# A change to a kernel

A Trainium2 kernel in Tile. Each change is traced through the code before it is run; then its result is given, and at the end why.

## The inputs

From the reference program:

~~~python
D_MODEL = 2048
BATCH = 1
SEQ = 256
DEPTH = 1
DILATED_GROUPS = ((128, 1), (512, 4), (2048, 16))
N_ATTN_GROUPS = len(DILATED_GROUPS)
HEADS_PER_GROUP = 4
HEAD_DIM = 128
N_ATTN_HEADS = N_ATTN_GROUPS * HEADS_PER_GROUP
QKV_W = N_ATTN_HEADS * HEAD_DIM
ATTN_OUT = HEADS_PER_GROUP * HEAD_DIM
REL_BUCKETS = 32
REL_MAX_DIST = 2048
D_INNER = 2 * D_MODEL
SSM_HEAD_DIM = 64
SSM_HEADS = D_INNER // SSM_HEAD_DIM
SSM_GROUPS = 8
HEADS_PER_SSM_GROUP = SSM_HEADS // SSM_GROUPS
D_STATE = 128
CONV_K = 4
CHUNK = 128
CONV_DIM = D_INNER + 2 * SSM_GROUPS * D_STATE
D_FF = ((8 * D_MODEL // 3 + 255) // 256) * 256
SPLITS = (QKV_W, QKV_W, QKV_W, D_INNER, CONV_DIM, SSM_HEADS, D_MODEL, D_MODEL)
N_IN = sum(SPLITS)
EPS = 1e-6
kernel_name = "hybrid_dilated_attn_ssd_gated_block"
_drawn_inputs = setup_inputs
def setup_inputs(seed: int = 0) -> dict:
    key = jax.random.key(seed)
    ks = jax.random.split(key, 24)
    f32 = jnp.float32
    def nrm(k, shape, s):
        return jax.random.normal(k, shape, f32) * s
    dt0 = jnp.exp(jax.random.uniform(ks[10], (DEPTH, SSM_HEADS), f32)
                  * (math.log(0.1) - math.log(0.001)) + math.log(0.001))
    return {
        "x": nrm(ks[0], (BATCH, SEQ, D_MODEL), 1.0),
        "c": nrm(ks[1], (BATCH, D_MODEL), 1.0),
        "rel_bias": nrm(ks[2], (REL_BUCKETS, N_ATTN_HEADS), 0.5),
        "norm1_w": 1.0 + nrm(ks[3], (DEPTH, D_MODEL), 0.05),
        "norm2_w": 1.0 + nrm(ks[4], (DEPTH, D_MODEL), 0.05),
        "w_mod": nrm(ks[5], (DEPTH, D_MODEL, 6 * D_MODEL), D_MODEL ** -0.5),
        "b_mod": nrm(ks[6], (DEPTH, 6 * D_MODEL), 0.01),
        "w_in": nrm(ks[7], (DEPTH, D_MODEL, N_IN), D_MODEL ** -0.5),
        "conv_w": nrm(ks[8], (DEPTH, CONV_K, CONV_DIM), CONV_K ** -0.5),
        "conv_b": nrm(ks[9], (DEPTH, CONV_DIM), 0.01),
        "dt_bias": dt0 + jnp.log(-jnp.expm1(-dt0)),
        "a_log": jnp.log(jax.random.uniform(ks[11], (DEPTH, SSM_HEADS), f32, 1.0, 16.0)),
        "d_skip": 1.0 + nrm(ks[12], (DEPTH, SSM_HEADS), 0.1),
        "ssm_norm_w": 1.0 + nrm(ks[13], (DEPTH, D_INNER), 0.05),
        "w_attn_proj": nrm(ks[14], (DEPTH, ATTN_OUT, D_MODEL), ATTN_OUT ** -0.5),
        "w_ssm_proj": nrm(ks[15], (DEPTH, D_INNER, D_MODEL), D_INNER ** -0.5),
        "w_out": nrm(ks[16], (DEPTH, D_MODEL, D_MODEL), D_MODEL ** -0.5),
        "w_ffn_in": nrm(ks[17], (DEPTH, D_MODEL, 2 * D_FF), D_MODEL ** -0.5),
        "w_ffn_out": nrm(ks[18], (DEPTH, D_FF, D_MODEL), D_FF ** -0.5),
        "final_norm_w": 1.0 + nrm(ks[19], (D_MODEL,), 0.05),
    }
def setup_inputs(seed=0):
    import zlib
    import numpy as np
    out = dict(_drawn_inputs(seed))
    spreads = {}
    factors = {'b_mod': 3.679, 'conv_b': 8.0, 'd_skip': 4.319, 'ssm_norm_w': 3.217}
    for name, (base, spread) in spreads.items():
        noise = np.random.default_rng([zlib.crc32(name.encode()), seed]).standard_normal(out[name].shape)
        drawn = base * np.exp(spread * noise) if base else spread * noise
        out[name] = __import__('jax').numpy.asarray(drawn.astype(out[name].dtype))
    for name, factor in factors.items():
        out[name] = (out[name] * factor).astype(out[name].dtype)
    return out
~~~

## The kernel

This version passes the check below. Parts that the changes do not touch are left out, as marked.

~~~python
import math
from contextlib import ExitStack
import numpy as np
import concourse.bass as bass
import concourse.tile as tile
from concourse import mybir
from concourse._compat import with_exitstack
F32 = mybir.dt.float32
FR = mybir.dt.float32r
AF = mybir.ActivationFunctionType
OP = mybir.AluOpType
AX = mybir.AxisListType
P = 128
D = 2048
S = 256
KT = D // P
DFF = 5632
DI = 4096
NH = 64
EPS = 1e-6
DILATIONS = (1, 4, 16)
REL_BUCKETS = 32
REL_MAX_DIST = 2048
NEG = -1.0e30
Q0, K0, V0, Z0, XS0, B0, C0, DT0, GA0, GS0 = (
    0, 1536, 3072, 4608, 8704, 12800, 13824, 14848, 14912, 16960)
NDIST = 384
def bucket_onehot():
    exact = REL_BUCKETS // 2
    oh = np.zeros((REL_BUCKETS + 1, len(DILATIONS), NDIST), np.float32)
    for g, dil in enumerate(DILATIONS):
        for i in range(NDIST):
# ... lines 33 to 44 left out
            oh[b, g, i] = 1.0
    return oh
class Stream:
    def __init__(self, emit_load, emit_split, emit_products):
        self.load, self.split, self.products = emit_load, emit_split, emit_products
        self.queue, self.tasks, self.it, self.credit = [], [], 0, 0.0
    def spawn(self, gen):
        t = {"gen": gen, "last": (-1, ""), "next": None, "banks": 0}
        self.tasks.append(t)
        self._advance(t, "")
        return t
    def _advance(self, t, kind):
        t["last"] = (self.it, kind)
        t["next"] = next(t["gen"], None)
        if t["next"] is None:
            self.tasks.remove(t)
    def finish(self, t):
        while t["next"] is not None:
            self._advance(t, t["next"][0])
    def vector_steps(self):
        for t in list(self.tasks):
            if t["next"] is None:
                continue
            kind, cost = t["next"][:2]
            if kind == "D" and t["last"][0] < self.it and self.credit > 0:
                self.credit -= cost
                t["banks"] = 0
                self._advance(t, "D")
    def tensor_steps(self):
        for t in list(self.tasks):
            if t["next"] is None or t["next"][0] != "P":
                continue
            banks = t["next"][1]
            if sum(o["banks"] for o in self.tasks) + banks > 3:
                continue
            if t["last"][0] < self.it or t["next"][2:]:
                t["banks"] += banks
                self._advance(t, "P")
                self.credit += 0.8
    def add(self, chunk):
        self.queue.append(chunk)
    def run(self, budget, until=0):
        while len(self.queue) > until:
            cur = self.queue.pop(0)
            if "parts" not in cur:
                cur["parts"] = self.split(cur)
            if cur["before"]:
                cur["before"]()
            if self.queue and "parts" not in self.queue[0]:
                self.queue[0]["parts"] = self.split(self.queue[0])
            self.it += 1
            self.credit = min(self.credit + budget * cur["time"] - cur["evac"], 3.0)
            self.vector_steps()
            self.products(cur)
            self.tensor_steps()
            if cur["after"]:
                cur["after"]()
# ... lines 102 to 107 left out
):
# ... lines 109 to 111 left out
     w_attn_proj, w_ssm_proj, w_out, w_ffn_in, w_ffn_out) = (
# ... lines 113 to 115 left out
    const = ctx.enter_context(tc.tile_pool(name="const", bufs=1))
    wraw = ctx.enter_context(tc.tile_pool(name="wraw", bufs=3))
    wsp = ctx.enter_context(tc.tile_pool(name="wsp", bufs=4))
    slots = ctx.enter_context(tc.tile_pool(name="slots", bufs=31))
    tmp = ctx.enter_context(tc.tile_pool(name="tmp", bufs=5))
    small = ctx.enter_context(tc.tile_pool(name="small", bufs=1))
    modp = ctx.enter_context(tc.tile_pool(name="modp", bufs=1))
    psA = ctx.enter_context(tc.tile_pool(name="psA", bufs=5, space=bass.MemoryType.PSUM))
    psB = ctx.enter_context(tc.tile_pool(name="psB", bufs=3, space=bass.MemoryType.PSUM))
    dram = ctx.enter_context(tc.tile_pool(name="dram", bufs=1, space=bass.MemoryType.DRAM))
    ctx.enter_context(tc.manual_schedule())
    uid = [0]
    def nm(s):
        uid[0] += 1
        return f"{s}{uid[0]}"
    def s4(a, b, dt=F32):
        return slots.tile([P, a, b], dt, tag="s", name=nm("s"), padded_shape=[P, a, 1024 // a])
    def t1(w=S):
        return tmp.tile([P, w], F32, tag="t", name=nm("t"), padded_shape=[P, S])
    def t2(w=512):
        return tmp.tile([P, w], F32, tag="w", bufs=3, name=nm("w"), padded_shape=[P, 512])
    def acc():
        return psA.tile([P, 512], F32, tag="a", name=nm("pa"))
    def misc():
        return psB.tile([P, 512], F32, tag="b", name=nm("pb"))
    V, A_, PE = nc.vector, nc.scalar, nc.tensor
    def flat(t):
        return t.rearrange("p a b -> p (a b)")
    ones = const.tile([P, P], F32, name="ones")
    ident = const.tile([P, P], F32, name="ident")
    flip = const.tile([P, P], F32, name="flip")
    triu = const.tile([P, P], F32, name="triu")
    later = const.tile([P, P], F32, name="later")
    epsb = const.tile([P, 1], F32, name="epsb")
    def rows(ap):
        return ap.rearrange("(r p) -> r p", p=P) if len(ap.shape) == 1 else ap.rearrange(
            "j (r p) -> (j r) p", p=P)
    def row_tile(eng, parts):
        r = t1(P)
        o = 0
        for ap, k in parts:
            eng.dma_start(r[o:o + k, :], rows(ap))
            o += k
        return r, o
    def columns(rt, name):
        r, n = rt
        ps = misc()
        PE.transpose(ps[:, :n], r[:n, :], ident[:n, :n])
        t = const.tile([P, n], F32, name=name)
        V.tensor_copy(t, ps[:, :n])
        return t
    r0 = row_tile(nc.sync, [(c, 16), (norm1_w, 16), (b_mod, 96)])
    xt = []
    for ci in range(2):
# ... lines 170 to 179 left out
    cs = const.tile([P, KT], F32, name="cs")
    ch = small.tile([P, KT], F32, name="ch")
    th = small.tile([P, KT], F32, name="th")
    V.tensor_scalar(ch, cT, 0.5, None, op0=OP.mult)
    A_.activation(th, ch, AF.Tanh)
    V.scalar_tensor_tensor(cs, th, 1.0, ch, op0=OP.add, op1=OP.mult)
# ... lines 186 to 191 left out
    def mod_load(sec, cb, kc):
        ws = []
        c0 = sec * D + cb * 512
        for i in range(2):
            w = s4(2, 512)
            r0 = kc * 512 + i * S
            nc.sync.dma_start(w, w_mod[r0:r0 + S, c0:c0 + 512].rearrange("(k p) n -> p k n", p=P))
            ws.append(w)
        return [ws[0][:, 0, :], ws[0][:, 1, :], ws[1][:, 0, :], ws[1][:, 1, :]]
    def mod_load1(sec, cb, kc):
        w = wraw.tile([P, 4, 512], F32, tag="raw", name=nm("wm"))
        c0 = sec * D + cb * 512
        nc.sync.dma_start(w, w_mod[kc * 512:(kc + 1) * 512, c0:c0 + 512].rearrange(
            "(k p) n -> p k n", p=P))
        return [w[:, k, :] for k in range(4)]
    def mod_block(ws, kc, a, kts=None):
        for k in range(4):
            kk = kts[k] if kts else kc * 4 + k
            d = a[:, kk % 2, :]
            if kc == 0 and k < 2:
                V.tensor_scalar(d, ws[k], cs[:, kk:kk + 1], None, op0=OP.mult)
            else:
                V.scalar_tensor_tensor(d, ws[k], cs[:, kk:kk + 1], d, op0=OP.mult, op1=OP.add)
    def mod_sum(a, sec, cb, dst):
        ps = misc()
        for j in range(4):
            for i in range(2):
                PE.matmul(ps[:, j:j + 1], a[:, i, j * P:(j + 1) * P], ones[:, 0:1],
                          start=(i == 0), stop=(i == 1))
        o = cb * 4
        return ps, dst[:, o:o + 4], bmT[:, sec * 16 + o:sec * 16 + o + 4]
    mods = {}
    for name in ("sh1", "sc1", "g1", "sh2", "sc2", "g2"):
        mods[name] = const.tile([P, KT], F32, name=name)
    sh1, sc1, g1, sh2, sc2, g2 = mods.values()
    def rstd_of(ss, n, w):
        r = small.tile([P, w], F32, tag="rs", bufs=4, name=nm("rs"))
        A_.activation(r, ss, AF.Sqrt, bias=epsb, scale=1.0 / n)
        r2 = small.tile([P, w], F32, tag="rr", bufs=4, name=nm("rr"))
        V.reciprocal(r2, r)
        return r2
    def act_of(tiles):
        return lambda kt: tiles[kt // 2][:, kt % 2, :]
    def split_affine(dst, src, s, b):
        A_.activation(dst[:, :S], src, AF.Identity, scale=s, bias=b)
        t = t1()
        V.tensor_scalar(t, src, s, b, op0=OP.mult, op1=OP.add)
        V.tensor_tensor(dst[:, S:], t, dst[:, :S], op=OP.subtract)
    def load_chunk(ch):
        ncol = ch["ncol"]
        raw = wraw.tile([P, 4, ncol], F32, tag="raw", name=nm("w"), padded_shape=[P, 4, 512])
        nc.sync.dma_start(raw, ch["w"][ch["r0"]:ch["r0"] + 512, ch["c0"]:ch["c0"] + ncol].rearrange(
            "(k p) n -> p k n", p=P))
        return raw
    def split_chunk(ch):
        raw = load_chunk(ch)
        got = []
        for k in (0, 2):
            hi = wsp.tile([P, 2, ch["ncol"]], FR, tag="hi", name=nm("hi"), padded_shape=[P, 2, 512])
            A_.copy(hi, raw[:, k:k + 2, :])
            lo = wsp.tile([P, 2, ch["ncol"]], FR, tag="lo", name=nm("lo"), padded_shape=[P, 2, 512])
            V.tensor_tensor(lo, raw[:, k:k + 2, :], hi, op=OP.subtract)
            got += [(hi[:, i, :], lo[:, i, :]) for i in range(2)]
        return got
    def products(ch):
        if ch["accs"] is None:
            ch["accs"] = ch["group"].setdefault("accs", ch["alloc"]())
        accs, parts, act, k0, last = ch["accs"], ch["parts"], ch["act"], ch["k0"], ch["last"]
        if ch["kind"] == "cm":
            for n in range(4):
                for k in range(4):
# ... lines 263 to 265 left out
                    PE.matmul(accs[n], hi[:, n * P:(n + 1) * P], a, start=(kk == 0), stop=False,
                              skip_group_check=True)
                    PE.matmul(accs[n][:, :S], lo[:, n * P:(n + 1) * P], a[:, :S], start=False,
                              stop=(kk == last), skip_group_check=True)
                if k0 + 3 == last:
                    ch["evacf"](n, accs[n])
        elif ch["kind"] == "cm1":
            for n in range(4):
                o = accs[n]
                for k in range(4):
                    kk = k0 + k
                    hi, lo = parts[k]
                    a = act(kk)
                    w1, w2 = hi[:, n * P:(n + 1) * P], lo[:, n * P:(n + 1) * P]
                    PE.matmul(o, w1, a[:, :S], start=(kk == 0 and n % 2 == 0), stop=False,
                              skip_group_check=True)
                    PE.matmul(o, w1, a[:, S:], start=False, stop=False, skip_group_check=True)
                    PE.matmul(o, w2, a[:, :S], start=False, stop=(kk == last), skip_group_check=True)
                if k0 + 3 == last:
                    ch["evacf"](n, o)
        else:
            for ci in range(2):
                o = accs[ci][:, :ch["ncol"]]
                for k in range(4):
                    kk = k0 + k
                    hi, lo = parts[k]
                    a = act(kk)
# ... lines 293 to 298 left out
    st = Stream(load_chunk, split_chunk, products)
    def chunk(kind, w, r0, c0, kc, nk, act, evac, group, cost=0.0, ncol=512, before=None, after=None,
              alloc=None):
        if alloc is None:
            alloc = lambda: [acc() for _ in range(4 if kind[:2] == "cm" else 2)]
        lastc = kc == nk // 4 - 1
        return dict(kind=kind, w=w, r0=r0 + kc * 512, c0=c0, k0=kc * 4, last=nk - 1, act=act,
                    evacf=evac, group=group, ncol=ncol, accs=None, alloc=alloc, before=before,
                    after=after if lastc else None, evac=cost if lastc else 0.0,
                    time=ncol / 512)
    def gemm(kind, w, r0, c0, nk, act, evac, cost=1.4, ncol=512, before=None, after=None):
        group = {}
        for kc in range(nk // 4):
            ch = chunk(kind, w, r0, c0, kc, nk, act, evac, group, cost, ncol,
                       (before or {}).get(kc), after)
            ch["accs"] = None
            ch["alloc"] = (lambda ch=ch: group.get("accs") or [
                acc() for _ in range(4 if kind == "cm" else 2)])
            st.add(ch)
    def evac_sum(dst, ps, scale=None):
        t = t1()
        if scale is None:
            A_.copy(t, ps[:, :S])
            V.tensor_tensor(dst, ps[:, S:], t, op=OP.add)
        else:
            A_.activation(t, ps[:, :S], AF.Copy, scale=scale)
            V.scalar_tensor_tensor(dst, ps[:, S:], scale, t, op0=OP.mult, op1=OP.add)
    xnT = [s4(4, S) for _ in range(4)]
    ssx = small.tile([P, 2], F32, name="ssx")
    for ci in range(2):
        sq = xnT[2 * ci:2 * ci + 2]
        p2 = small.tile([P, 2], F32, tag="p2", bufs=2, name=nm("p2"))
# ... lines 331 to 334 left out
    for ci in range(2):
# ... lines 336 to 338 left out
        ps = misc()
# ... lines 340 to 346 left out
    hact = act_of(hx)
    qT, kT, vt = [s4(4, S) for _ in range(2)] + [None], [s4(4, S), None, None], [None] * 3
    first = [(qT[0], Q0), (kT[0], K0), (qT[1], Q0 + 512)]
    fbank = [psA.tile([P, 512], F32, tag="a", name=nm("fb")) for _ in range(5)] + [misc()]
    groups = [{} for _ in first]
    def first_chunks(cb):
        for f, (t, c0) in enumerate(first):
            st.add(chunk("cm1", w_in, 0, c0, cb, KT, hact,
                         lambda n, ps, t=t: A_.copy(t[:, n, :], ps), groups[f],
                         alloc=lambda f=f: [fbank[2 * f + n // 2][:, (n % 2) * S:(n % 2 + 1) * S]
                                            for n in range(4)]))
    for cb in range(4):
        asc = modp.tile([P, 2, 512], F32, tag="ma", name=nm("ma"))
        ash = s4(2, 512)
# ... lines 361 to 374 left out
        ps = misc()
# ... lines 376 to 394 left out
    vec = {}
    def vectors():
        rt = [row_tile(nc.gpsimd, [(conv_w[0:2], 96)]), row_tile(nc.gpsimd, [(conv_w[2:4], 96)]),
              row_tile(nc.gpsimd, [(conv_b, 48), (norm2_w, 16), (ssm_norm_w, 32)])]
        d2 = small.tile([2, 32], F32, name="d2")
        nc.gpsimd.dma_start(d2, d_skip.rearrange("(t j) -> j t", j=2))
        e2 = small.tile([2, P], F32, name="e2")
        nc.gpsimd.affine_select(e2.rearrange("p (j f) -> p j f", j=2), ones[:2, :].rearrange(
            "p (j f) -> p j f", j=2), pattern=[[1, 2], [0, 64]], compare_op=OP.is_equal, fill=0.0,
            base=0, channel_multiplier=-1)
        yield "D", 0.0
        yield "D", 0.0
        ps = []
        for r, n in rt:
            yield "P", 1
            p = misc()
            PE.transpose(p[:, :n], r[:n, :], ident[:n, :n])
            yield "D", 0.2
            t = const.tile([P, n], F32, name=nm("v"))
            m = n if n == 96 and len(ps) < 2 else 48
            V.tensor_scalar(t[:, :m], p[:, :m], 0.5, None, op0=OP.mult)
            if m < n:
                V.tensor_copy(t[:, m:n], p[:, m:n])
            ps.append(t)
        vec["cw"] = [ps[0][:, :48], ps[0][:, 48:], ps[1][:, :48], ps[1][:, 48:]]
        vec["cb"], vec["n2"], vec["ns"] = ps[2][:, :48], ps[2][:, 48:64], ps[2][:, 64:96]
        yield "P", 1
        p = misc()
        PE.matmul(p[:, :32], e2, d2, start=True, stop=True)
        yield "D", 0.2
        vec["d"] = const.tile([P, 32], F32, name="dcol")
        V.tensor_copy(vec["d"], p[:, :32])
    bias = [None] * 3
    fd = dram.tile([4, 3, NDIST], F32, name="fd")
    def biases():
        tab = small.tile([REL_BUCKETS + 1, 12], F32, name="tab")
        V.memset(tab[REL_BUCKETS:REL_BUCKETS + 1, :], NEG)
        nc.gpsimd.dma_start(tab[:REL_BUCKETS, :], rel_bias)
        ohs = []
        for g in range(3):
            oh = t2(NDIST)[:REL_BUCKETS + 1]
            nc.gpsimd.dma_start(oh, onehot[:, g, :])
            ohs.append(oh)
        yield "D", 0.0
        for g in range(3):
            yield "P", 1
            ps = misc()
            PE.matmul(ps[:4, :NDIST], tab[:, g * 4:(g + 1) * 4], ohs[g], start=True, stop=True)
            yield "D", 0.4
            V.tensor_copy(ohs[g][:4], ps[:4, :NDIST])
            nc.gpsimd.dma_start(fd[:, g, :], ohs[g][:4])
        yield "D", 0.0
        trs = []
        for g in range(3):
            tr = s4(4, S)
            f0 = fd[:, g, :]
            nc.gpsimd.dma_start(tr, bass.AP(tensor=f0.tensor, offset=f0.offset,
                                            ap=[[1, P], [3 * NDIST, 4], [1, S]]))
            trs.append(tr)
        yield "D", 0.0
        for g in range(3):
            bias[g] = s4(4, S)
            for i in range(2):
                yield "P", 1
                ps = misc()
                PE.matmul(ps, flip, flat(trs[g][:, 2 * i:2 * i + 2, :]), start=True, stop=True)
                yield "D", 0.1
                A_.copy(flat(bias[g][:, 2 * i:2 * i + 2, :]), ps)
    def mod_task(secs):
        for sec, dst in secs:
            for cb in range(4):
                a = modp.tile([P, 2, 512], F32, tag="ma", name=nm("ma"))
                for kc in range(4):
                    yield "D", 2.7
                    mod_block(mod_load1(sec, cb, kc), kc, a)
                    yield "D", 0.0
                yield "P", 1
                ps, d, b = mod_sum(a, sec, cb, dst)
                yield "D", 0.1
                V.tensor_tensor(d, ps[:, :4], b, op=OP.add)
    def rows_of(col, dst):
        for cb in range(4):
# ... lines 477 to 486 left out
            yield "D", 0.1
            A_.copy(dst[-1][:, cb % 2, :], ps)
    dtx = const.tile([P, 2, NH], F32, name="dtx")
    nac = const.tile([P, 2, NH], F32, name="nac")
    w2 = const.tile([P, NH], F32, name="w2")
    dtb = t1(NH)
    nc.gpsimd.dma_start(dtb, dt_bias[None, :].to_broadcast([P, NH]))
    negA = small.tile([P, NH], F32, name="negA")
    nc.gpsimd.dma_start(negA, a_log[None, :].to_broadcast([P, NH]))
    acd = dram.tile([NH, S], F32, name="acd")
    def dt_evac(ci, ps):
        V.tensor_tensor(dtx[:, ci, :], ps, dtb, op=OP.add)
    def dt_task():
        sm = lambda: small.tile([P, 2, NH], F32, tag="sm", bufs=3, name=nm("sm"))
        av, ev, pl = sm(), sm(), sm()
        yield "D", 0.2
        A_.activation(negA, negA, AF.Exp)
        V.scalar_tensor_tensor(av, dtx, -1.0, dtx, op0=OP.mult, op1=OP.max)
        A_.activation(ev, av, AF.Exp, scale=-1.0)
        yield "D", 2.3
        V.tensor_scalar(av, ev, 2.0, None, op0=OP.add)
        V.reciprocal(av, av)
        V.tensor_tensor(ev, ev, av, op=OP.mult)
        V.tensor_tensor(av, ev, ev, op=OP.mult)
        V.tensor_scalar(pl, av, 1.0 / 17, 1.0 / 15, op0=OP.mult, op1=OP.add)
        yield "D", 2.5
        for k in (13, 11, 9, 7, 5, 3, 1):
            V.tensor_tensor(pl, pl, av, op=OP.mult)
            V.tensor_scalar(pl, pl, 1.0 / k, None, op0=OP.add)
        V.scalar_tensor_tensor(pl, pl, 2.0, ev, op0=OP.mult, op1=OP.mult)
        V.scalar_tensor_tensor(dtx, dtx, 0.0, pl, op0=OP.max, op1=OP.add)
        dta = av
        for ci in range(2):
            V.scalar_tensor_tensor(dta[:, ci, :], dtx[:, ci, :], -1.0, negA, op0=OP.mult, op1=OP.mult)
        yield "P", 1
        pa, pb = misc(), misc()
        for ci in range(2):
            PE.matmul(pa[:, ci * NH:(ci + 1) * NH], triu, dta[:, ci, :], start=True, stop=True)
        PE.matmul(pa[:, 2 * NH:3 * NH], later, dta[:, 0, :], start=True, stop=True)
        for ci in range(2):
            PE.matmul(pb[:NH, ci * P:(ci + 1) * P], dta[:, ci, :], triu, start=True, stop=True)
        yield "D", 0.8
        V.tensor_scalar(flat(nac), pa[:, :2 * NH], -1.0, None, op0=OP.mult)
        A_.activation(pl[:, 0, :], pa[:, 2 * NH:3 * NH], AF.Exp)
        V.tensor_tensor(w2, dtx[:, 0, :], pl[:, 0, :], op=OP.mult)
        acs = t1()[:NH]
        V.tensor_copy(acs, pb[:NH, :S])
        nc.gpsimd.dma_start(acd, acs)
    scale = 1.0 / math.sqrt(P)
    at = [None, None]
    def attention():
        for i in range(2):
            at[i] = s4(2, 512, FR)
        pieces = [(0, (0, 1, 2)), (1, (0, 1)), (1, (2,))]
        for h in range(4):
            yield "P", 3, True
            lps = []
            for ci, gs in pieces:
                nk = (ci + 1) * P
                ps = misc()
                for i, g in enumerate(gs):
                    PE.matmul(ps[:, i * nk:(i + 1) * nk], qT[g][:, h, ci * P:(ci + 1) * P],
                              kT[g][:, h, :nk], start=True, stop=True)
                lps.append(ps)
            yield "D", 3.2
            lg = [s4(3, S) for _ in range(2)]
            for (ci, gs), ps in zip(pieces, lps):
                nk = (ci + 1) * P
                for i, g in enumerate(gs):
                    V.scalar_tensor_tensor(lg[ci][:, g, :nk], ps[:, i * nk:(i + 1) * nk], scale,
                                           bias[g][:, h, S - nk:], op0=OP.mult, op1=OP.add)
            sme = []
            for ci in range(2):
                L = lg[ci][:, :3, :(ci + 1) * P]
                mx = small.tile([P, 1], F32, name=nm("mx"), tag="mx", bufs=4)
                V.tensor_reduce(mx, L, op=OP.max, axis=AX.XY)
                V.tensor_scalar(mx, mx, -1.0, None, op0=OP.mult)
                s_ = small.tile([P, 1], F32, name=nm("sm_"), tag="sme", bufs=4)
# ... lines 565 to 567 left out
            for ci in range(2):
                L = lg[ci][:, :3, :(ci + 1) * P]
# ... lines 570 to 573 left out
            for ci, gs in pieces:
                nk = (ci + 1) * P
                ps = misc()
                for i, g in enumerate(gs):
                    for kt in range(ci + 1):
                        PE.transpose(ps[:, i * nk + kt * P:i * nk + (kt + 1) * P],
                                     lg[ci][:, g, kt * P:(kt + 1) * P], ident)
                tps.append(ps)
            yield "D", 0.1
            pT = [s4(3, S) for _ in range(2)]
            for (ci, gs), ps in zip(pieces, tps):
                nk = (ci + 1) * P
                A_.copy(pT[ci][:, gs[0]:gs[0] + len(gs), :nk],
                        ps[:, :len(gs) * nk].rearrange("p (a b) -> p a b", b=nk))
            yield "P", 1, True
# ... lines 589 to 597 left out
            yield "D", 0.4
            dst = at[h // 2][:, h % 2, :]
            A_.copy(dst[:, :S], aT[:, :S])
            V.tensor_tensor(dst[:, S:], aT[:, :S], dst[:, :S], op=OP.subtract)
    def conv_taps(u, a, ct, ns):
        for n in ns:
            for j in (2, 1, 0):
                d = 3 - j
                V.scalar_tensor_tensor(a[:, n, d:], u[:, n, :S - d], vec["cw"][j][:, ct + n:ct + n + 1],
                                       a[:, n, d:], op0=OP.mult, op1=OP.add)
    def conv_first(u, a, ct):
        for n in range(4):
            A_.activation(a[:, n, :], u[:, n, :], AF.Identity, scale=vec["cw"][3][:, ct + n:ct + n + 1],
                          bias=vec["cb"][:, ct + n:ct + n + 1])
    def conv_task(u, a, ct):
        yield "D", 0.1
        conv_first(u, a, ct)
        for ns in ((0, 1), (2, 3)):
            yield "D", 2.0
            conv_taps(u, a, ct, ns)
        yield "D", 0.1
        A_.activation(u, a, AF.Tanh)
        yield "D", 1.1
        V.scalar_tensor_tensor(a, u, 1.0, a, op0=OP.add, op1=OP.mult)
    def silu_task(z):
        t = s4(4, S)
        yield "D", 0.1
        A_.activation(t, z, AF.Tanh)
        yield "D", 1.1
        V.scalar_tensor_tensor(z, t, 1.0, z, op0=OP.add, op1=OP.mult)
    triu_b = triu[:, None, :].to_broadcast([P, 2, P])
    ys = [None] * 8
    def ssd(g, u, BT, CT, zz, zready):
        a = s4(4, S)
        ct0, h0 = g * 4, g * 8
        ES = s4(2, 512)
        E, stt = ES[:, 0, :].rearrange("p (a b) -> p a b", a=4), ES[:, 1, :]
        R = []
        def load_r(i):
            r = s4(4, S)
            src = acd[h0 + i * 4:h0 + i * 4 + 4, :]
            nc.gpsimd.dma_start(r, bass.AP(tensor=src.tensor, offset=src.offset,
                                         ap=[[0, P], [S, 4], [1, S]]))
            R.append(r)
            for j in range(2):
                A_.activation(E[j * 64:(j + 1) * 64, 2 * i:2 * i + 2, :],
                              R[i][j * 64:(j + 1) * 64, j::2, P:], AF.Exp)
        def seg(i):
            for h in range(4):
                hh = h0 + i * 4 + h
                for ci in range(2):
                    v = R[i][:, h, ci * P:(ci + 1) * P]
                    V.tensor_scalar(v, v, nac[:, ci, hh:hh + 1], 0.0, op0=OP.add, op1=OP.min)
        yield "D", 1.1
        conv_first(u, a, ct0)
        load_r(0)
        seg(0)
        yield "D", 2.0
        A_.activation(R[0], R[0], AF.Exp)
        conv_taps(u, a, ct0, (0, 1))
        yield "D", 2.0
        conv_taps(u, a, ct0, (2, 3))
        yield "D", 1.1
        A_.activation(u, a, AF.Tanh)
        load_r(1)
        seg(1)
        yield "D", 1.1
        A_.activation(R[1], R[1], AF.Exp)
        V.scalar_tensor_tensor(a, u, 1.0, a, op0=OP.add, op1=OP.mult)
        xsT = a
        def turn(ci):
            ps = misc()
            for ct in range(4):
                PE.transpose(ps[:, ct * P:(ct + 1) * P], xsT[:, ct, ci * P:(ci + 1) * P], ident)
            return ps.rearrange("p (h q) -> p h q", h=8)
        def per_head(v):
            return v[:, :, None].to_broadcast([P, 8, 64])
        def heads(v):
            return v.rearrange("p (h q) -> p h q", h=8)
        yield "P", 2, True
        pc = misc()
        for ci in range(2):
# ... lines 680 to 684 left out
        bc = t2(S + P)
        cbm, bt = bc[:, :S], bc[:, S:]
# ... lines 687 to 694 left out
        ps = misc()
        PE.matmul(ps, bt, xd2, start=True, stop=True)
        px = turn(1)
        yield "D", 1.8
        A_.copy(stt, ps)
        V.tensor_tensor(heads(xdt[:, 1, :]), px, per_head(dtx[:, 1, h0:h0 + 8]), op=OP.mult)
        def weigh(i):
            V.tensor_tensor(R[i], R[i], cbm[:, None, :].to_broadcast([P, 4, S]), op=OP.mult)
        def diag(i):
            ps = misc()
            for k in range(2):
                ct = 2 * i + k
                for j in range(2):
                    for ci in range(2):
                        PE.matmul(ps[j * 64:(j + 1) * 64, k * S + ci * P:k * S + (ci + 1) * P],
                                  xdt[:, ci, (2 * ct + j) * 64:(2 * ct + j + 1) * 64],
                                  R[i][:, 2 * k + j, ci * P:(ci + 1) * P], start=True, stop=True)
            return ps
        y = s4(4, S)
        def skip(i, ps):
            for k in range(2):
                ct = 2 * i + k
                V.scalar_tensor_tensor(y[:, ct, :], xsT[:, ct, :], vec["d"][:, ct0 + ct:ct0 + ct + 1],
                                       ps[:, k * S:(k + 1) * S], op0=OP.mult, op1=OP.add)
# ... lines 719 to 736 left out
        V.tensor_tensor(y, y, zz, op=OP.mult)
# ... lines 738 to 742 left out
        ps = misc()
        for ci in range(2):
# ... lines 745 to 749 left out
        for ci in range(2):
            V.tensor_scalar(dg[:, ci * P:(ci + 1) * P], ident, rs[:, ci:ci + 1], None, op0=OP.mult)
        yield "P", 1, True
        ps = misc()
# ... lines 754 to 757 left out
    BUDGET = 2.7
    spawn, finish = st.spawn, st.finish
    def sum_to(t, s=None):
        return lambda n, ps: evac_sum(t[:, n, :], ps, s)
    tk = {}
    tk["vec"] = spawn(vectors())
    tk["bias"] = spawn(biases())
    for lst, g, c0 in ((kT, 1, K0 + 512), (qT, 2, Q0 + 1024), (kT, 2, K0 + 1024)):
        lst[g] = s4(4, S)
        gemm("cm", w_in, 0, c0, KT, hact, sum_to(lst[g]))
        st.run(BUDGET, 2)
    tk["mod"] = spawn(mod_task(((2, g1), (3, sh2), (4, sc2), (5, g2))))
    gemm("tm", w_in, 0, DT0, KT, hact, dt_evac, ncol=NH,
         after=lambda: tk.__setitem__("dt", spawn(dt_task())))
    for g in range(3):
        vt[g] = s4(2, 512)
        gemm("tm", w_in, 0, V0 + g * 512, KT, hact,
             lambda ci, ps, t=vt[g]: A_.copy(t[:, ci, :], ps), cost=0.0)
    def start_attention():
        finish(tk["bias"])
        tk["att"] = spawn(attention())
    st.queue[-1]["after"] = start_attention
    st.run(BUDGET, 2)
    bc = {}
    for half in range(2):
        def start_conv(k, c0):
            finish(tk["vec"])
            a = s4(4, S)
            bc[k + "o"] = a
            tk[k] = spawn(conv_task(bc[k + "u"], a, (c0 - XS0) // P + half * 4))
        for k, c0 in (("B", B0), ("C", C0)):
            u = s4(4, S)
            bc[k + "u"] = u
            gemm("cm", w_in, 0, c0 + half * 512, KT, hact, sum_to(u),
                 after=lambda k=k, c0=c0: start_conv(k, c0))
            st.run(BUDGET, 2)
        for gg in range(4):
            g = half * 4 + gg
            u, zz, zready = s4(4, S), s4(4, S), []
            def start_ssd(g=g, gg=gg, u=u, zz=zz, zready=zready):
                finish(tk["B"])
                finish(tk["C"])
                finish(tk["dt"])
                finish(tk["att"])
                tk["y", g] = spawn(ssd(g, u, bc["Bo"][:, gg, :], bc["Co"][:, gg, :], zz, zready))
            gemm("cm", w_in, 0, XS0 + g * 512, KT, hact, sum_to(u), after=start_ssd)
            gemm("cm", w_in, 0, Z0 + g * 512, KT, hact, sum_to(zz, 0.5),
                 after=lambda zz=zz, zready=zready: zready.append(spawn(silu_task(zz))))
            st.run(BUDGET, 2)
    yt = [None] * 16
    def split_y(g):
        for i in range(2):
            t = s4(2, 512, FR)
            for k in range(2):
                ct = 2 * i + k
                nw = vec["ns"][:, g * 4 + ct:g * 4 + ct + 1]
                A_.activation(t[:, k, :S], ys[g][:, ct, :], AF.Copy, scale=nw)
                V.scalar_tensor_tensor(t[:, k, S:], ys[g][:, ct, :], nw, t[:, k, :S].bitcast(F32),
                                       op0=OP.mult, op1=OP.subtract)
            yt[2 * g + i] = t
    def split_task(gs):
        for g in gs:
            while g == 4 and not hdone:
                yield "W", 0.0
            yield "D", 1.4
            split_y(g)
# ... lines 824 to 826 left out
        for b, c0 in enumerate((GS0, GA0)):
            t = s4(4, S)
            def tanh_task(t):
                yield "D", 0.1
                A_.activation(t, t, AF.Tanh)
# ... lines 832 to 841 left out
    def merge_task(gs, ga, ts):
        yield "D", 1.1
        V.tensor_tensor(gs, gs, ga, op=OP.add)
        for i in range(2):
            A_.activation(ts[i][:, :, :S], gs[:, 2 * i:2 * i + 2, :], AF.Copy, scale=0.5)
        yield "D", 1.2
        for i in range(2):
            V.scalar_tensor_tensor(ts[i][:, :, S:], gs[:, 2 * i:2 * i + 2, :], 0.5,
                                   ts[i][:, :, :S].bitcast(F32), op0=OP.mult, op1=OP.subtract)
    for n4 in range(4):
        gs, ga = gates[0][n4], gates[1][n4]
        def proj_evac(t):
            def f(n, ps):
                u = t1()
                evac_sum(u, ps)
                V.scalar_tensor_tensor(t[:, n, :], t[:, n, :], 1.0, u, op0=OP.add, op1=OP.mult)
            return f
        before = None
        if n4 == 0:
            def split_until(g):
                while yt[2 * min(g, 7) + 1] is None:
                    st._advance(tk["split"], "D")
            before = {k: (lambda k=k: (hdone.append(1), split_until(k + 2))) for k in range(8)}
        gemm("cm", w_ssm_proj, 0, n4 * 512, DI // P, yact, proj_evac(gs), cost=2.8, before=before)
        def start_merge(gs=gs, ga=ga, n4=n4):
            ts = [s4(2, 512, FR) for _ in range(2)]
            mt.extend(ts)
            tk["m", n4] = spawn(merge_task(gs, ga, ts))
        gemm("cm", w_attn_proj, 0, n4 * 512, 4, aact, proj_evac(ga), cost=2.8,
             before={0: lambda: finish(tk["att"])}, after=start_merge)
        st.run(BUDGET, 2)
    mact = lambda kt: mt[kt // 2][:, kt % 2, :]
    x1, x1T, g1b = [], [], []
    ss1 = small.tile([P, 2, 4], F32, name="ss1")
# ... lines 876 to 888 left out
    def start_g1():
        finish(tk["mod"])
        tk["g1b"] = spawn(rows_of(g1, g1b))
# ... lines 892 to 895 left out
        def out_evac(ci, ps, t=t, n4=n4):
            if n4 == 0 and ci == 0:
                finish(tk["g1b"])
            u = t2()
            V.tensor_tensor(u, ps, g1b[n4 // 2][:, n4 % 2, :], op=OP.mult)
            V.tensor_tensor(t[:, ci, :], t[:, ci, :], u, op=OP.add)
            A_.activation(u, t[:, ci, :], AF.Square, accum_out=ss1[:, ci, n4:n4 + 1])
        before = {3: (lambda n4=n4: finish(tk["m", 3]))} if n4 == 0 else {}
# ... lines 904 to 908 left out
    def total(ss):
        s = small.tile([P, 2], F32, tag="tot", name=nm("tot"))
        V.tensor_reduce(s, ss, op=OP.add, axis=AX.X)
        return rstd_of(s, D, 2)
    h2 = [None] * 8
    rb = {}
    def norm2():
# ... lines 916 to 920 left out
        for ci in range(2):
            V.tensor_scalar(dg[:, ci * P:(ci + 1) * P], ident, r1[:, ci:ci + 1], None, op0=OP.mult)
        ps = misc()
        PE.matmul(ps[:, :S], ones, dg, start=True, stop=True)
        R = t1()
        V.tensor_copy(R, ps[:, :S])
        rb["r"] = R
    def make_h2(n4):
        if n4 == 0:
            norm2()
        V.tensor_tensor(x1T[n4], x1T[n4], rb["r"][:, None, :].to_broadcast([P, 4, S]), op=OP.mult)
        for i in range(2):
            t = s4(2, 512, FR)
            for k in range(2):
                j = 2 * i + k
                kt = n4 * 4 + j
                split_affine(t[:, k, :], x1T[n4][:, j, :], sc2[:, kt:kt + 1], sh2[:, kt:kt + 1])
            h2[n4 * 2 + i] = t
    h2act = act_of(h2)
    g2b, fwb = [], []
    ss2 = small.tile([P, 2, 4], F32, name="ss2")
    def up_task(u, gt, gk, ts):
        finish(gk)
        yield "D", 1.1
        V.tensor_tensor(u, u, gt, op=OP.mult)
        for i in range(2):
            A_.copy(ts[i][:, :, :S], u[:, 2 * i:2 * i + 2, :])
        yield "D", 1.2
        for i in range(2):
            V.tensor_tensor(ts[i][:, :, S:], u[:, 2 * i:2 * i + 2, :], ts[i][:, :, :S], op=OP.subtract)
    def load_fwb():
        for i in range(2):
            t = s4(2, 512)
            fwb.append(t)
            nc.gpsimd.dma_start(flat(t), final_norm_w[None, i * 1024:(i + 1) * 1024].to_broadcast([P, 1024]))
    j0 = 0
    for part, nj in enumerate((6, 5)):
        ft, ups = [], []
        for j in range(j0, j0 + nj):
            gt, u = s4(4, S), s4(4, S)
            before = {0: lambda: (make_h2(0), make_h2(1)), 1: lambda: make_h2(2),
                      2: lambda: make_h2(3)} if j == 0 else None
            gk = []
            gemm("cm", w_ffn_in, 0, j * 512, KT, h2act, sum_to(gt, 0.5), before=before,
                 after=lambda gt=gt, gk=gk: gk.append(spawn(silu_task(gt))))
            def start_up(u=u, gt=gt, gk=gk, ft=ft, ups=ups):
                ts = [s4(2, 512, FR) for _ in range(2)]
                ft.extend(ts)
                ups.append(spawn(up_task(u, gt, gk[0], ts)))
            gemm("cm", w_ffn_in, 0, DFF + j * 512, KT, h2act, sum_to(u), after=start_up)
            st.run(BUDGET, 2)
            if part == 0 and j == 4:
# ... lines 973 to 975 left out
            def down_evac(ci, ps, n4=n4, part=part):
                t = x1[n4]
                u = t2()
                V.tensor_tensor(u, ps, g2b[n4 // 2][:, n4 % 2, :], op=OP.mult)
                V.tensor_tensor(t[:, ci, :], t[:, ci, :], u, op=OP.add)
                if part == 1:
                    A_.activation(u, t[:, ci, :], AF.Square, accum_out=ss2[:, ci, n4:n4 + 1])
            def scale_task(n4=n4):
                yield "D", 1.2
                t = x1[n4]
                V.tensor_tensor(t, t, fwb[n4 // 2][:, n4 % 2, None, :].rearrange(
                    "p a b -> p a b").to_broadcast([P, 2, 512]), op=OP.mult)
# ... lines 988 to 1007 left out
_INS = ['x', 'c', 'rel_bias', 'norm1_w', 'norm2_w', 'w_mod', 'b_mod', 'w_in', 'conv_w', 'conv_b',
        'dt_bias', 'a_log', 'd_skip', 'ssm_norm_w', 'w_attn_proj', 'w_ssm_proj', 'w_out',
        'w_ffn_in', 'w_ffn_out', 'final_norm_w']
def kernel(**inputs):
# ... lines 1012 to 1017 left out
    for name, a in ins.items():
        arrays[f"in_{name}_dram"] = a
        args.append(nc.dram_tensor(f"in_{name}_dram", a.shape, mybir.dt.from_np(a.dtype),
                                   kind="ExternalInput").ap())
    args.append(nc.dram_tensor("out_0_dram", (1, S, D), F32, kind="ExternalOutput").ap())
# ... lines 1023 to 1027 left out
~~~

## The check

Each version is built for the chip and then run in the instruction-level simulator with its race detector on. The run must end, and the outputs must be finite and agree with the reference within bounds. A version can fail by a data race, a semaphore race, a deadlock, NaN or inf, wrong values, a read of memory that it has not written, or a refusal by the build. The simulator fills memory that was never written with NaN and refuses most reads of bytes that still belong to an earlier tile. Tile gives a tile its slot at its first write; tiles of one tag take their slots in the order in which the code first writes them, while other ready work may be reordered; a deadlock over slots is found when the kernel is built. The race detector takes semaphore waits and drains, with what follows from them, as order. Queue order serves between TensorE's matmuls and transposes, except in the row-tile case below; on another engine it does not order a compute instruction's write after an earlier compute instruction's read, whatever the distance. It also counts as data races, when nothing orders them, two engines on one PSUM bank and 32-partition quadrant, reads included; two matmuls from different row tiles of one tiling mode into one bank and quadrant; and two Pool instructions in which different Q7 cores both read or both write the same 16 partitions, the cores being counted from each operand's start partition. A wait on an engine's compute instruction covers its earlier compute instructions. Most reads of SBUF or PSUM bytes last written under another tensor's name are refused, padding included.

## Change 1, to the kernel above

~~~diff
--- before.py
+++ after.py
@@ -48,9 +48,10 @@
     def __init__(self, emit_load, emit_split, emit_products):
         self.load, self.split, self.products = emit_load, emit_split, emit_products
         self.queue, self.tasks, self.it, self.credit = [], [], 0, 0.0
-    def spawn(self, gen):
-        t = {"gen": gen, "last": (-1, ""), "next": None, "banks": 0}
+    def spawn(self, gen, rank=1):
+        t = {"rank": rank, "gen": gen, "last": (-1, ""), "next": None, "banks": 0}
         self.tasks.append(t)
+        self.tasks.sort(key=lambda o: o["rank"])
         self._advance(t, "")
         return t
     def _advance(self, t, kind):
@@ -133,7 +134,7 @@
     def t1(w=S):
         return tmp.tile([P, w], F32, tag="t", name=nm("t"), padded_shape=[P, S])
     def t2(w=512):
-        return tmp.tile([P, w], F32, tag="w", bufs=3, name=nm("w"), padded_shape=[P, 512])
+        return tmp.tile([P, w], F32, tag="w", bufs=4, name=nm("w"), padded_shape=[P, 512])
     def acc():
         return psA.tile([P, 512], F32, tag="a", name=nm("pa"))
     def misc():
@@ -271,7 +272,7 @@
                     ch["evacf"](n, accs[n])
         elif ch["kind"] == "cm1":
             for n in range(4):
-                o = accs[n]
+                o = accs[n // 2][:, (n % 2) * S:(n % 2 + 1) * S]
                 for k in range(4):
                     kk = k0 + k
                     hi, lo = parts[k]
@@ -281,8 +282,8 @@
                               skip_group_check=True)
                     PE.matmul(o, w1, a[:, S:], start=False, stop=False, skip_group_check=True)
                     PE.matmul(o, w2, a[:, :S], start=False, stop=(kk == last), skip_group_check=True)
-                if k0 + 3 == last:
-                    ch["evacf"](n, o)
+                if k0 + 3 == last and n % 2:
+                    ch["evacf"](n // 2, accs[n // 2])
         else:
             for ci in range(2):
                 o = accs[ci][:, :ch["ncol"]]
@@ -315,6 +316,14 @@
             ch["alloc"] = (lambda ch=ch: group.get("accs") or [
                 acc() for _ in range(4 if kind == "cm" else 2)])
             st.add(ch)
+    def pair_to(t, scale=None):
+        def f(b, ps):
+            d = flat(t[:, 2 * b:2 * b + 2, :])
+            if scale is None:
+                A_.copy(d, ps)
+            else:
+                A_.activation(d, ps, AF.Copy, scale=scale)
+        return f
     def evac_sum(dst, ps, scale=None):
         t = t1()
         if scale is None:
@@ -352,9 +361,7 @@
     def first_chunks(cb):
         for f, (t, c0) in enumerate(first):
             st.add(chunk("cm1", w_in, 0, c0, cb, KT, hact,
-                         lambda n, ps, t=t: A_.copy(t[:, n, :], ps), groups[f],
-                         alloc=lambda f=f: [fbank[2 * f + n // 2][:, (n % 2) * S:(n % 2 + 1) * S]
-                                            for n in range(4)]))
+                         pair_to(t), groups[f], alloc=lambda f=f: fbank[2 * f:2 * f + 2]))
     for cb in range(4):
         asc = modp.tile([P, 2, 512], F32, tag="ma", name=nm("ma"))
         ash = s4(2, 512)
@@ -534,11 +541,10 @@
         nc.gpsimd.dma_start(acd, acs)
     scale = 1.0 / math.sqrt(P)
     at = [None, None]
-    def attention():
-        for i in range(2):
-            at[i] = s4(2, 512, FR)
+    def attention(half):
+        at[half] = s4(2, 512, FR)
         pieces = [(0, (0, 1, 2)), (1, (0, 1)), (1, (2,))]
-        for h in range(4):
+        for h in (2 * half, 2 * half + 1):
             yield "P", 3, True
             lps = []
             for ci, gs in pieces:
@@ -549,7 +555,7 @@
                               kT[g][:, h, :nk], start=True, stop=True)
                 lps.append(ps)
             yield "D", 3.2
-            lg = [s4(3, S) for _ in range(2)]
+            lg = [t2(3 * P).rearrange("p (a b) -> p a b", a=3), s4(3, S)]
             for (ci, gs), ps in zip(pieces, lps):
                 nk = (ci + 1) * P
                 for i, g in enumerate(gs):
@@ -580,7 +586,7 @@
                                      lg[ci][:, g, kt * P:(kt + 1) * P], ident)
                 tps.append(ps)
             yield "D", 0.1
-            pT = [s4(3, S) for _ in range(2)]
+            pT = [t2(3 * P).rearrange("p (a b) -> p a b", a=3), s4(3, S)]
             for (ci, gs), ps in zip(pieces, tps):
                 nk = (ci + 1) * P
                 A_.copy(pT[ci][:, gs[0]:gs[0] + len(gs), :nk],
@@ -600,9 +606,9 @@
             A_.copy(dst[:, :S], aT[:, :S])
             V.tensor_tensor(dst[:, S:], aT[:, :S], dst[:, :S], op=OP.subtract)
     def conv_taps(u, a, ct, ns):
-        for n in ns:
-            for j in (2, 1, 0):
-                d = 3 - j
+        for j in (2, 1, 0):
+            d = 3 - j
+            for n in ns:
                 V.scalar_tensor_tensor(a[:, n, d:], u[:, n, :S - d], vec["cw"][j][:, ct + n:ct + n + 1],
                                        a[:, n, d:], op0=OP.mult, op1=OP.add)
     def conv_first(u, a, ct):
@@ -633,38 +639,34 @@
         ES = s4(2, 512)
         E, stt = ES[:, 0, :].rearrange("p (a b) -> p a b", a=4), ES[:, 1, :]
         R = []
-        def load_r(i):
+        def decays(i):
             r = s4(4, S)
             src = acd[h0 + i * 4:h0 + i * 4 + 4, :]
             nc.gpsimd.dma_start(r, bass.AP(tensor=src.tensor, offset=src.offset,
-                                         ap=[[0, P], [S, 4], [1, S]]))
+                                           ap=[[0, P], [S, 4], [1, S]]))
             R.append(r)
             for j in range(2):
                 A_.activation(E[j * 64:(j + 1) * 64, 2 * i:2 * i + 2, :],
-                              R[i][j * 64:(j + 1) * 64, j::2, P:], AF.Exp)
-        def seg(i):
+                              r[j * 64:(j + 1) * 64, j::2, P:], AF.Exp)
             for h in range(4):
-                hh = h0 + i * 4 + h
                 for ci in range(2):
-                    v = R[i][:, h, ci * P:(ci + 1) * P]
-                    V.tensor_scalar(v, v, nac[:, ci, hh:hh + 1], 0.0, op0=OP.add, op1=OP.min)
-        yield "D", 1.1
+                    v = r[:, h, ci * P:(ci + 1) * P]
+                    A_.activation(v, v, AF.Exp, bias=nac[:, ci, h0 + i * 4 + h:h0 + i * 4 + h + 1])
+        yield "D", 0.1
         conv_first(u, a, ct0)
-        load_r(0)
-        seg(0)
         yield "D", 2.0
-        A_.activation(R[0], R[0], AF.Exp)
         conv_taps(u, a, ct0, (0, 1))
+        decays(0)
         yield "D", 2.0
         conv_taps(u, a, ct0, (2, 3))
+        decays(1)
+        yield "D", 0.1
+        A_.activation(u, a, AF.Tanh)
         yield "D", 1.1
-        A_.activation(u, a, AF.Tanh)
-        load_r(1)
-        seg(1)
-        yield "D", 1.1
-        A_.activation(R[1], R[1], AF.Exp)
         V.scalar_tensor_tensor(a, u, 1.0, a, op0=OP.add, op1=OP.mult)
         xsT = a
+        for k in ("B", "C"):
+            finish(tk[k])
         def turn(ci):
             ps = misc()
             for ct in range(4):
@@ -699,7 +701,8 @@
         A_.copy(stt, ps)
         V.tensor_tensor(heads(xdt[:, 1, :]), px, per_head(dtx[:, 1, h0:h0 + 8]), op=OP.mult)
         def weigh(i):
-            V.tensor_tensor(R[i], R[i], cbm[:, None, :].to_broadcast([P, 4, S]), op=OP.mult)
+            V.scalar_tensor_tensor(R[i], R[i], 1.0, cbm[:, None, :].to_broadcast([P, 4, S]),
+                                   op0=OP.min, op1=OP.mult)
         def diag(i):
             ps = misc()
             for k in range(2):
@@ -762,48 +765,59 @@
     tk = {}
     tk["vec"] = spawn(vectors())
     tk["bias"] = spawn(biases())
-    for lst, g, c0 in ((kT, 1, K0 + 512), (qT, 2, Q0 + 1024), (kT, 2, K0 + 1024)):
+    bc = {}
+    def q_or_k(lst, g, c0):
         lst[g] = s4(4, S)
-        gemm("cm", w_in, 0, c0, KT, hact, sum_to(lst[g]))
+        gemm("cm", w_in, 0, c0 + g * 512, KT, hact, sum_to(lst[g]))
         st.run(BUDGET, 2)
-    tk["mod"] = spawn(mod_task(((2, g1), (3, sh2), (4, sc2), (5, g2))))
+    def b_and_c(half):
+        def start_conv(k, c0, u):
+            finish(tk["vec"])
+            a = s4(4, S)
+            bc[k, half] = a
+            tk[k] = spawn(conv_task(u, a, (c0 - XS0) // P + half * 4), 0)
+        for k, c0 in (("B", B0), ("C", C0)):
+            u = s4(4, S)
+            gemm("cm1", w_in, 0, c0 + half * 512, KT, hact, pair_to(u), cost=0.0,
+                 after=lambda k=k, c0=c0, u=u: start_conv(k, c0, u))
+            st.run(BUDGET, 2)
+    def x_and_z(g, order="xz"):
+        u, zz, zready = s4(4, S), s4(4, S), []
+        half, gg = g // 4, g % 4
+        def start_ssd():
+            finish(tk["dt"])
+            finish(tk["att0"])
+            finish(tk["att1"])
+            tk["y", g] = spawn(ssd(g, u, bc["B", half][:, gg, :], bc["C", half][:, gg, :], zz, zready))
+        for o in order:
+            if o == "x":
+                gemm("cm1", w_in, 0, XS0 + g * 512, KT, hact, pair_to(u), cost=0.0, after=start_ssd)
+            else:
+                gemm("cm1", w_in, 0, Z0 + g * 512, KT, hact, pair_to(zz, 0.5), cost=0.0,
+                     after=lambda: zready.append(spawn(silu_task(zz))))
+            st.run(BUDGET, 2)
+    tk["mod"] = spawn(mod_task(((2, g1), (3, sh2), (4, sc2), (5, g2))), 9)
+    q_or_k(kT, 1, K0)
+    b_and_c(0)
     gemm("tm", w_in, 0, DT0, KT, hact, dt_evac, ncol=NH,
          after=lambda: tk.__setitem__("dt", spawn(dt_task())))
+    q_or_k(qT, 2, Q0)
+    q_or_k(kT, 2, K0)
     for g in range(3):
         vt[g] = s4(2, 512)
         gemm("tm", w_in, 0, V0 + g * 512, KT, hact,
              lambda ci, ps, t=vt[g]: A_.copy(t[:, ci, :], ps), cost=0.0)
     def start_attention():
         finish(tk["bias"])
-        tk["att"] = spawn(attention())
+        for i in range(2):
+            tk[f"att{i}"] = spawn(attention(i), 0)
     st.queue[-1]["after"] = start_attention
     st.run(BUDGET, 2)
-    bc = {}
-    for half in range(2):
-        def start_conv(k, c0):
-            finish(tk["vec"])
-            a = s4(4, S)
-            bc[k + "o"] = a
-            tk[k] = spawn(conv_task(bc[k + "u"], a, (c0 - XS0) // P + half * 4))
-        for k, c0 in (("B", B0), ("C", C0)):
-            u = s4(4, S)
-            bc[k + "u"] = u
-            gemm("cm", w_in, 0, c0 + half * 512, KT, hact, sum_to(u),
-                 after=lambda k=k, c0=c0: start_conv(k, c0))
-            st.run(BUDGET, 2)
-        for gg in range(4):
-            g = half * 4 + gg
-            u, zz, zready = s4(4, S), s4(4, S), []
-            def start_ssd(g=g, gg=gg, u=u, zz=zz, zready=zready):
-                finish(tk["B"])
-                finish(tk["C"])
-                finish(tk["dt"])
-                finish(tk["att"])
-                tk["y", g] = spawn(ssd(g, u, bc["Bo"][:, gg, :], bc["Co"][:, gg, :], zz, zready))
-            gemm("cm", w_in, 0, XS0 + g * 512, KT, hact, sum_to(u), after=start_ssd)
-            gemm("cm", w_in, 0, Z0 + g * 512, KT, hact, sum_to(zz, 0.5),
-                 after=lambda zz=zz, zready=zready: zready.append(spawn(silu_task(zz))))
-            st.run(BUDGET, 2)
+    x_and_z(0, "zx")
+    for g in range(1, 8):
+        if g == 4:
+            b_and_c(1)
+        x_and_z(g)
     yt = [None] * 16
     def split_y(g):
         for i in range(2):
@@ -868,7 +882,7 @@
             mt.extend(ts)
             tk["m", n4] = spawn(merge_task(gs, ga, ts))
         gemm("cm", w_attn_proj, 0, n4 * 512, 4, aact, proj_evac(ga), cost=2.8,
-             before={0: lambda: finish(tk["att"])}, after=start_merge)
+             before={0: lambda: (finish(tk["att0"]), finish(tk["att1"]))}, after=start_merge)
         st.run(BUDGET, 2)
     mact = lambda kt: mt[kt // 2][:, kt % 2, :]
     x1, x1T, g1b = [], [], []
@@ -939,6 +953,9 @@
     h2act = act_of(h2)
     g2b, fwb = [], []
     ss2 = small.tile([P, 2, 4], F32, name="ss2")
+    def gate_task(t):
+        yield "D", 0.1
+        A_.activation(t, t, AF.Silu)
     def up_task(u, gt, gk, ts):
         finish(gk)
         yield "D", 1.1
@@ -961,8 +978,8 @@
             before = {0: lambda: (make_h2(0), make_h2(1)), 1: lambda: make_h2(2),
                       2: lambda: make_h2(3)} if j == 0 else None
             gk = []
-            gemm("cm", w_ffn_in, 0, j * 512, KT, h2act, sum_to(gt, 0.5), before=before,
-                 after=lambda gt=gt, gk=gk: gk.append(spawn(silu_task(gt))))
+            gemm("cm", w_ffn_in, 0, j * 512, KT, h2act, sum_to(gt), before=before,
+                 after=lambda gt=gt, gk=gk: gk.append(spawn(gate_task(gt))))
             def start_up(u=u, gt=gt, gk=gk, ft=ft, ups=ups):
                 ts = [s4(2, 512, FR) for _ in range(2)]
                 ft.extend(ts)
~~~

### Trace

1. The diff, in order.
- `spawn` takes a rank and sorts `tasks`.
- `t2` (tag "w") goes from 3 to 4 bufs of 2048 bytes.
- `cm1` takes two whole PSUM banks instead of four half-bank views, and evacuates on odd `n`.
- `pair_to` copies one bank into two of the four rows of a slot tile; `first_chunks` uses it.
- `attention(half)` covers two heads; `lg[0]` and `pT[0]` move to tag "w".
- `conv_taps` swaps its loops.
- `decays` does exp with a bias on ScalarE and no clamp; `weigh` clamps at 1.0.
- `ssd` finishes the B and C convs itself.
- The driver becomes `q_or_k`, `b_and_c`, `x_and_z`; B, C, X and Z use `cm1`.
- `gate_task` uses `AF.Silu`, with the gate unscaled.

2. Does `sort` break a loop over tasks? `vector_steps` and `tensor_steps` iterate `list(self.tasks)`, a copy, and test `t["next"] is None`. A task finished inside another's advance is skipped. The sort is stable, so equal ranks keep spawn order.

3. `cm1` through `gemm`. The alloc gives `4 if kind == "cm" else 2`, so 2 banks of [P,512]. Chunk 0: n=0, kk=0 has start=True and clears the bank's bits. n=1 writes columns 256..511 with start=False where the bits are clear, so it overwrites. n=2 restarts in bank 1. Middle chunk, k0=4: no start, all adds. Last chunk, k0=12: k0+3 == 15; n=1 evacuates bank 0 and n=3 bank 1. Each bank is read only after both its halves are complete. The products w_hi·a_hi, w_hi·a_lo and w_lo·a_hi are the three that `cm` formed. `first_chunks` passes `fbank[0:2]`, `[2:4]`, `[4:6]`, the same banks as before.

4. `pair_to`: `flat(t[:, 2*b:2*b+2, :])` is 512 contiguous fp32, and b=0,1 covers all four rows. ScalarE reads PSUM and writes SBUF, which is legal. With scale 0.5, zz holds z/2, as `silu_task` expects. For B, C and X no scale is used, as with `sum_to(u)`.

5. Small attention tiles. `t2(3 * P)` viewed as 3×128: ci=0 uses nk=128, so `lg[0][:, g, :128]` fits exactly and `L` is the whole view. The transposes read kt=0 only. `pT[0]` takes gs (0,1,2) at width 128. Tag "w": `biases` holds three tiles but is finished before attention spawns. `lg[0]` is last read by the transposes issued before `pT[0]` is written. Each half task therefore needs one tile at a time, or two briefly, against 4.

6. Can `finish` on a half starve psB, which has 3 bufs? Let V's last chunk be iteration T. With enough credit, att0 (first in rank) takes 3 banks at T+1. att1's request for 3 stays blocked by `> 3` while att0 holds banks, and att1 takes 3 only if every other task holds none. Z0 and X0 make 8 chunks, so `start_ssd` runs after T+8 with att1 in progress. Within one half, `finish` reads each group before that half's next write; its following P appears to take three as well (its yield is not printed). If credit runs short, mod might hold one bank beside a one-bank step of an attention half; mod reaches a P only once per nine D steps. The danger is small but not excluded.

7. Names and keys. `bc["B", 0]` is stored in `start_conv`, before X0's `after`. `tk["dt"]` is set by the DT0 gemm, which precedes V. Closures in `x_and_z` are per call. `ssd(3)` may find `tk["B"]` already the second half's, but `ssd(0)` to `ssd(2)` pass the same `finish` lines for the first half, and rank-0 convs run ahead. `ssd(4)` spawns after both second-half convs. `vec` is finished in `start_conv`, so `conv_first` has its columns.

8. Slots of tag "s", 31 in all. Before the first ssd: hx 8, q 3, k 3, v 3, bias 3, B and C 2, at 2, `lg[1]` and `pT[1]` 2, zz 1, silu t 1, u 1: 29. Later q, k, v and bias are free. Overlap of two ssds existed before; the second R tile now lives a little longer, but zero evacuation cost and the low rank of mod make ssd advance faster. The full peak cannot be formed from the printed lines.

9. SBUF bytes per partition.
- slots 126976, wraw 24576, wsp 32768, t 5120, w 8192, ma 4096: 201728.
- const: five 512, column tile 512, cs 64, mods 384, vec 1152, dcol 128, dtx 512, nac 512, w2 256, epsb 32: about 6112.
- small: sm 1536, e2 512, negA 256, d2 128, ch and th 128, and the rest padded to 32 about 770: about 3330.

Total about 211170, against about 212800 (about 208 KiB, the usable figure in the Trainium skill's "SBUF — State Buffer"). About 1650 bytes are left for unseen small tiles, so it fits, narrowly.

10. `decays`. E reads `r` before the in-place exp; both are on ScalarE and Tile orders the overlap. `v` becomes exp(ac_l − ac_s), with `nac` as a [P,1] fp32 bias. For l ≥ s it is at most 1. For l < s the exponent is positive: with A up to 16 and dt averaging 0.1 to 0.2 in the larger heads, 128 steps sum past 88, so exp gives inf in masked positions. Does inf propagate? `weigh` does min(inf, 1.0) = 1.0, then multiplies by `cbm`, where `triu_b` appears to have put 0 (the line is left out). The result is finite, never inf·0. Only a simulator that rejects a non-finite intermediate would fail here; the stated check asks for finite outputs.

11. `conv_taps`: for each n the taps still run j=2,1,0 into `a[:, n]`; the order of sums per element is unchanged. Tile supplies the same-engine waits.

12. `AF.Silu` on the unscaled gate equals (tanh(g/2)+1)·g/2, so the value is right. The Trainium skill's "ScalarE: Activation LUTs" lists Silu among the functions, and says table loads are placed before an activation that needs them. `up_task` calls `finish(gk)` with a one-entry list filled first: it passes `gk[0]`, a task dict. Good.

13. Weighing: no certain fault was found. The remaining risks are inf inside R, slot or bank pressure under the new order, Silu in the simulator, and the narrow SBUF margin. The riskiest new access is the unclamped exp in `decays`, closed by `op0=OP.min, op1=OP.mult` with 1.0 in `weigh`. The forecast is a pass.

Verdict before the run: it passes the check (chance of passing: 66 in 100).

### Result

The version produced NaN or inf.

~~~text
NonfiniteError: dt.float32@s614_4051_set+512:[[1024, 128], [1, 128]]_acted has 1874 nonfinite elements, 11.43798828125%
~~~

## Trying a fix

Step 10 has the overflow. The bias form of `A_.activation(v, v, AF.Exp, ...)` in `decays` writes a 128 × 128 piece; 1874 of its 16384 elements, 11.438 percent, are nonfinite. The simulator rejects this output before `weigh` clamps it, so the clamp must precede `Exp`.

~~~diff
--- before.py
+++ after.py
@@ -652,5 +652,7 @@
                 for ci in range(2):
                     v = r[:, h, ci * P:(ci + 1) * P]
-                    A_.activation(v, v, AF.Exp, bias=nac[:, ci, h0 + i * 4 + h:h0 + i * 4 + h + 1])
+                    hh = h0 + i * 4 + h
+                    V.tensor_scalar(v, v, nac[:, ci, hh:hh + 1], 0.0, op0=OP.add, op1=OP.min)
+            A_.activation(r, r, AF.Exp)
         yield "D", 0.1
         conv_first(u, a, ct0)
~~~

Every exponent is now at most 0 when `Exp` reads it, so `r` stays finite and unmasked values keep their meaning. E still reads raw `r` first, and Tile orders that read before the VectorE write. No tile, slot or PSUM bank is added and no yield moves. The first version was built and reached simulation, so a slot deadlock is unlikely. The later SSD steps, `AF.Silu` and left-out lines could still hide a second fault; a pass is likelier. Chance of passing: 80 in 100.

The patched version passed the check.

The run confirms that clamping before `Exp` removes the fault; the patched version was not run on a chip. The patch cures it: `r` no longer takes an inf. It gives up part of the change, since eight add-and-clamp steps per `decays` call return to VectorE, while the `yield "D"` costs stay unchanged. The `op0=OP.min` in `weigh` is now redundant. The forecast's remark on left-out lines was a guess.

## Why change 1 failed

The deciding rule is that a nonfinite intermediate fails: the message names an on-chip tile and an activation's result, not an output. Before the change `seg` clamped the exponent at 0.0 with `op1=OP.min`, so `AF.Exp` never met a positive one. By the code only the checker objects: `op0=OP.min` with 1.0 turns an inf into 1.0, the value that the earlier kernel had there. This was not run on a chip.

The trace in hindsight. Step 10 went wrong at its end. After deriving the overflow it closed the matter with the later clamp and the claim that "the stated check asks for finite outputs". It assumed that only outputs are inspected. The check also lists "NaN or inf" as a failure without limiting it to outputs.

The removed line in `seg` was a second sign: it clamped the exponent before `AF.Exp`, while the new `weigh` clamps the result afterwards.

Step 13 repeated the mistake by naming `op0=OP.min, op1=OP.mult` as what closes the riskiest access. That line bounds what the later product sees, not what the exp writes.

The byte sums of step 9 recount correctly.

To carry over. When a change moves a clamp from an exp's argument to its result, bound the argument over masked positions too: under this check an inf written by the activation fails even if the next instruction clamps it.
